# A change to a kernel

A Trainium2 kernel in Tile. Each change is traced through the code before it is run; then its result is given, and at the end why.

## The inputs

From the reference program:

~~~python
D_MODEL = 2048
BATCH = 1
SEQ = 256
DEPTH = 2
N_MIXERS = 2
NORM_EPS = 1e-6
S5_GROUP = 16
S5_GROUPS = D_MODEL // S5_GROUP
S5_STATE = 64
S5_CHUNK = 1024
HEAD_DIM = 64
N_HEADS = D_MODEL // HEAD_DIM
KV_HEADS = N_HEADS // 8
GROUP = N_HEADS // KV_HEADS
Q_DIM = N_HEADS * HEAD_DIM
KV_DIM = KV_HEADS * HEAD_DIM
QKV_DIM = Q_DIM + 2 * KV_DIM
WINDOW = 128
ATTN_BLOCK = 128
D_FF = ((8 * D_MODEL // 3 + 255) // 256) * 256
kernel_name = "hybrid_s5_swa_sink_alibi_swiglu"
_drawn_inputs = setup_inputs
def setup_inputs(seed: int = 0) -> dict:
    key = jax.random.key(seed)
    ks = jax.random.split(key, 20)
    n_a = (DEPTH + 1) // 2
    n_b = DEPTH // 2
    nrm = jax.random.normal
    f32 = jnp.float32
    x = nrm(ks[0], (BATCH, SEQ, D_MODEL), f32)
    norm_mix = 1.0 + 0.02 * nrm(ks[1], (DEPTH, D_MODEL), f32)
    s5_a_re = -0.5 * jnp.exp(0.05 * nrm(ks[2], (n_a, S5_GROUPS, S5_STATE), f32))
    s5_a_im = math.pi * jnp.arange(S5_STATE, dtype=f32)[None, None, :] + 0.02 * nrm(ks[3], (n_a, S5_GROUPS, S5_STATE), f32)
    s5_log_step = jax.random.uniform(ks[4], (n_a, S5_GROUPS), f32, minval=math.log(1e-3), maxval=math.log(1e-1))
    s5_b_re = nrm(ks[5], (n_a, S5_GROUPS, S5_STATE, S5_GROUP), f32) * (2 * S5_GROUP) ** -0.5
    s5_b_im = nrm(ks[6], (n_a, S5_GROUPS, S5_STATE, S5_GROUP), f32) * (2 * S5_GROUP) ** -0.5
    s5_c_re = nrm(ks[7], (n_a, S5_GROUPS, S5_GROUP, S5_STATE), f32) * S5_STATE ** -0.5
    s5_c_im = nrm(ks[8], (n_a, S5_GROUPS, S5_GROUP, S5_STATE), f32) * S5_STATE ** -0.5
    s5_d = nrm(ks[9], (n_a, D_MODEL), f32)
    s5_w_glu = nrm(ks[10], (n_a, D_MODEL, 2 * D_MODEL), f32) * D_MODEL ** -0.5
    attn_w_qkv = nrm(ks[11], (n_b, D_MODEL, QKV_DIM), f32) * D_MODEL ** -0.5
    attn_b_qkv = 0.02 * nrm(ks[12], (n_b, QKV_DIM), f32)
    attn_sinks = 0.5 * nrm(ks[13], (n_b, N_HEADS), f32)
    attn_w_o = nrm(ks[14], (n_b, Q_DIM, D_MODEL), f32) * Q_DIM ** -0.5
    norm_ffn = 1.0 + 0.02 * nrm(ks[15], (DEPTH, D_MODEL), f32)
    ffn_w_gate = nrm(ks[16], (DEPTH, D_MODEL, D_FF), f32) * D_MODEL ** -0.5
    ffn_w_up = nrm(ks[17], (DEPTH, D_MODEL, D_FF), f32) * D_MODEL ** -0.5
    ffn_w_down = nrm(ks[18], (DEPTH, D_FF, D_MODEL), f32) * D_FF ** -0.5
    norm_final = 1.0 + 0.02 * nrm(ks[19], (D_MODEL,), f32)
    return {"x": x, "norm_mix": norm_mix, "s5_a_re": s5_a_re, "s5_a_im": s5_a_im,
            "s5_log_step": s5_log_step, "s5_b_re": s5_b_re, "s5_b_im": s5_b_im,
            "s5_c_re": s5_c_re, "s5_c_im": s5_c_im, "s5_d": s5_d, "s5_w_glu": s5_w_glu,
            "attn_w_qkv": attn_w_qkv, "attn_b_qkv": attn_b_qkv, "attn_sinks": attn_sinks,
            "attn_w_o": attn_w_o, "norm_ffn": norm_ffn, "ffn_w_gate": ffn_w_gate,
            "ffn_w_up": ffn_w_up, "ffn_w_down": ffn_w_down, "norm_final": norm_final}
def setup_inputs(seed=0):
    import zlib
    import numpy as np
    out = dict(_drawn_inputs(seed))
    spreads = {}
    factors = {'norm_mix': 4.409,
     's5_a_re': 8.0,
     'attn_b_qkv': 3.699,
     'norm_ffn': 2.814,
     'norm_final': 2.913}
    for name, (base, spread) in spreads.items():
        noise = np.random.default_rng([zlib.crc32(name.encode()), seed]).standard_normal(out[name].shape)
        drawn = base * np.exp(spread * noise) if base else spread * noise
        out[name] = __import__('jax').numpy.asarray(drawn.astype(out[name].dtype))
    for name, factor in factors.items():
        out[name] = (out[name] * factor).astype(out[name].dtype)
    return out
~~~

## The kernel

This version passes the check below. Parts that the changes do not touch are left out, as marked.

~~~python
from contextlib import ExitStack
import concourse.bass as bass
import concourse.tile as tile
from concourse import mybir
from concourse._compat import with_exitstack
from concourse.masks import make_identity
F32 = mybir.dt.float32
F32R = mybir.dt.float32r
I32 = mybir.dt.int32
AF = mybir.ActivationFunctionType
ALU = mybir.AluOpType
AX = mybir.AxisListType
PSUM = bass.MemoryType.PSUM
P = 128
D = 2048
T = 256
KT = D // P
NCH = D // 512
EPS = 1e-6
FF = 5632
FFC = FF // 512
FF_GROUPS = ((0, 1, 2), (3, 4, 5), (6, 7, 8), (9, 10))
G = 128
NS = 64
GC = 16
L = 4
NK = T // L
PAIRS = G // 2
HEADS = 32
HD = 64
WIN = 128
NEG = -1.0e30
MAGIC = 12582912.0
SIN_C = (-1.66666666e-01, 8.33333097e-03, -1.98408609e-04, 2.75252571e-06, -2.38889893e-08)
COS_C = (-0.5, 4.16666665e-02, -1.38888842e-03, 2.48010396e-05, -2.75246582e-07, 1.99073248e-09)
EXP_C = (1.0, 0.5, 0.16666415, 0.04166635, 0.00837516, 0.00139411)
def bc(ap, axis, n):
    v = ap.unsqueeze(axis)
    shape = list(v.shape)
    shape[axis] = n
    return v.to_broadcast(shape)
# ... lines 42 to 48 left out
):
    nc = tc.nc
    V, S, PL, PE = nc.vector, nc.scalar, nc.gpsimd, nc.tensor
    uid = [0]
    def nm(s):
        uid[0] += 1
        return f"{s}_{uid[0]}"
    x = x[0]
    out = out[0]
    cp = ctx.enter_context(tc.tile_pool(name="cp", bufs=1))
    pp = ctx.enter_context(tc.tile_pool(name="pp", bufs=4))
    def turned_tile(name):
        return pp.tile([P, 2, 4, T], F32R, tag="b8", name=nm(name))
    def normed_tile(name):
        return wp.tile([P, 2, 4, T], F32R, tag="xt", name=nm(name), bufs=4)
    class Weights:
        def __init__(self):
            self.src, self.raw, self.hl = [], [], []
            self.pools = []
            self.used = 0
        def add(self, ap):
            self.src.append(ap)
        def load(self, upto):
            while len(self.raw) < min(upto, len(self.src)):
                i = len(self.raw)
                t = pp.tile([P, 4, 512], F32, tag="raw", name=nm("raw"), bufs=2)
                nc.sync.dma_start(t, self.src[i].rearrange("(a p) n -> p a n", p=P))
                self.raw.append(t)
        def split(self, upto):
            while len(self.hl) < min(upto, len(self.src)):
                i = len(self.hl)
                self.load(i + 1)
                pool, n = self.pools[0]
                if len(self.pools) > 1:
                    at = i % sum(n for _, n in self.pools)
                    for pool, n in self.pools:
                        if at < n:
                            break
                        at -= n
                hi = pool.tile([P, 4, 512], F32R, tag="wh", name=nm("wh"), bufs=n)
                lo = pool.tile([P, 4, 512], F32R, tag="wl", name=nm("wl"), bufs=n)
                S.activation(hi, self.raw[i], AF.Copy)
                V.tensor_tensor(lo, self.raw[i], hi.bitcast(F32), op=ALU.subtract)
                self.hl.append((hi, lo))
        def next(self):
            i = self.used
            self.used += 1
            self.split(i + 3)
            self.load(i + 5)
            return self.hl[i]
    W = Weights()
# ... lines 100 to 103 left out
    def add_ffn(i):
        def gu(c):
            for w in (w_gate, w_up):
                for q in range(4):
                    W.add(w[i, 512 * q : 512 * (q + 1), 512 * c : 512 * (c + 1)])
        def down(g):
            for n in range(NCH):
                for c in FF_GROUPS[g]:
                    W.add(w_down[i, 512 * c : 512 * (c + 1), 512 * n : 512 * (n + 1)])
        ffn_order(gu, down)
    def ffn_order(gu, down):
        done = 0
        for g, chunks in enumerate(FF_GROUPS):
            for n, c in enumerate(chunks):
                gu(c)
                if n == 0 and g > 0:
                    down(g - 1)
        down(len(FF_GROUPS) - 1)
    add_ffn(0)
    for c in (4, 0, 1, 2, 3):
# ... lines 124 to 129 left out
    ident = cp.tile([P, P], F32, name="ident")
    make_identity(nc, ident)
    def s5():
        gt = []
        st = ExitStack()
        with st:
            sp = st.enter_context(tc.tile_pool(name="s5", bufs=1))
            ps = st.enter_context(tc.tile_pool(name="s5ps", bufs=8, space=PSUM))
            def big(shape, name):
                return sp.tile(shape, F32, tag="b8", name=nm(name), bufs=12)
            def lent(shape, name):
                return pp.tile(shape, F32, tag="b8", name=nm(name))
            def bank(shape, name="ps"):
                return ps.tile(shape, F32, tag="ps", name=nm(name))
            early = ExitStack()
            vst = ExitStack()
            vp = vst.enter_context(tc.tile_pool(name="s5v", bufs=1, side="right"))
            ep = early.enter_context(tc.tile_pool(name="s5early", bufs=1))
            are = ep.tile([G, NS], F32, name="are")
            aim = ep.tile([G, NS], F32, name="aim")
            ls = ep.tile([G, 1], F32, name="ls")
            gn = ep.tile([G, GC], F32, name="gn")
            nc.sync.dma_start(ls, log_step[0].unsqueeze(1))
            nc.scalar.dma_start(are, a_re[0])
            nc.sync.dma_start(aim, a_im[0])
            xv = x.rearrange("(k j) d -> k j d", j=L)
            xk = [big([NK, D], "xk") for _ in range(L)]
            Bn = lent([G, 2, NS, GC], "Bn")
            Cn = lent([G, GC, 2, NS], "Cn")
            nc.scalar.dma_start(gn, norm_mix[0].rearrange("(g c) -> g c", c=GC))
            nc.sync.dma_start(xk[0], xv[:, 0, :])
            nc.sync.dma_start(xk[1], xv[:, 1, :])
            nc.sync.dma_start(Bn[:, 0], b_re[0])
            nc.sync.dma_start(xk[2], xv[:, 2, :])
            nc.sync.dma_start(Bn[:, 1], b_im[0])
            nc.sync.dma_start(xk[3], xv[:, 3, :])
            drow = sp.tile([PAIRS, 32], F32, name="drow")
            grow_ = sp.tile([PAIRS, 32], F32, name="grow_")
            nc.sync.dma_start(drow, d_skip[0].rearrange("(a b) -> a b", b=32))
            nc.sync.dma_start(grow_, norm_mix[0].rearrange("(a b) -> a b", b=32))
            nc.sync.dma_start(Cn[:, :, 0], c_re[0])
            nc.sync.dma_start(Cn[:, :, 1], c_im[0])
            W.load(2)
            one = sp.tile([P, 1], F32, name="one")
            V.memset(one, 1.0)
            warm = sp.tile([P, 2], F32, name="warm")
            S.activation(warm[:, 0:1], one, AF.Sqrt)
            io = ep.tile([P, 1], I32, name="io")
            PL.iota(io, pattern=[[0, 1]], base=0, channel_multiplier=1)
            ib = ep.tile([P, 1], I32, name="ib")
            V.tensor_scalar(ib, io, 4, 1, ALU.logical_shift_right, ALU.bitwise_and)
            mask = sp.tile([P, 2], F32, name="mask")
            V.tensor_copy(mask[:, 1:2], ib)
            V.tensor_scalar(mask[:, 0:1], mask[:, 1:2], -1.0, 1.0, ALU.mult, ALU.add)
            sgn = sp.tile([P, 1], F32, name="sgn")
            V.memset(sgn[:NS], 1.0)
            V.memset(sgn[NS:], -1.0)
            def lay(nat, name, sign):
                o = big([P, G, GC], name)
                for c4 in range(0, GC, 4):
                    pt = bank([P, 4, G])
                    for c in range(4):
                        PE.transpose(pt[:, c], nat(c4 + c), ident)
                    S.activation(o[:, :, c4 : c4 + 4], pt.rearrange("p c g -> p g c"), AF.Copy, scale=sign)
                return o
            def swapped(a, name, s0, s1):
                o = big([P, G, GC], name)
                V.tensor_scalar(o[:NS], a[NS:], s0, None, ALU.mult)
                V.tensor_scalar(o[NS:], a[:NS], s1, None, ALU.mult)
                return o
            ssq = sp.tile([NK, L], F32, name="ssq")
            for j in range(L):
                junk = big([NK, D], "junk")
                S.activation(junk, xk[j], AF.Square, accum_out=ssq[:, j : j + 1])
            for ri in range(2):
                PL.tensor_tensor(Bn[:, ri], Bn[:, ri], bc(gn, 1, NS), op=ALU.mult)
            B1 = lay(lambda c: Bn.rearrange("p r s c -> p (r s) c")[:, :, c], "B1", 1.0)
            n_small = [0]
            def small(shape, dt=F32):
                n_small[0] += 1
                return ep.tile(shape, dt, name=f"sm{n_small[0]}")
            def exp(t, shape):
                a, n, r, p = small(shape), small(shape), small(shape), small(shape)
                V.tensor_scalar(a, t, -87.0, 88.0, ALU.max, ALU.min)
                V.tensor_scalar(n, a, 1.4426950408889634, MAGIC, ALU.mult, ALU.add)
                V.tensor_scalar(n, n, MAGIC, None, ALU.subtract)
                V.scalar_tensor_tensor(r, n, -0.693359375, a, ALU.mult, ALU.add)
                V.scalar_tensor_tensor(r, n, 2.12194440e-4, r, ALU.mult, ALU.add)
                V.tensor_scalar(p, r, EXP_C[-1], None, ALU.mult)
                for c in EXP_C[-2::-1]:
                    V.scalar_tensor_tensor(p, p, c, r, ALU.add, ALU.mult)
                e = small(shape, I32)
                V.tensor_scalar(e, n, 127.0, 8388608.0, ALU.add, ALU.mult)
                V.scalar_tensor_tensor(p, p, 1.0, e.bitcast(F32), ALU.add, ALU.mult)
# ... lines 224 to 245 left out
            LP = ep.tile([G, L, 2, NS], F32, name="LP")
# ... lines 247 to 249 left out
            def cmul(o, a, b, n):
                br = bc(b[:, 0, 0], 1, n)
                bi = bc(b[:, 0, 1], 1, n)
                t = ep.tile([G, L, NS], F32, tag="cm", name=nm("cm"), bufs=2)[:, :n]
                u = ep.tile([G, L, NS], F32, tag="cm", name=nm("cm"), bufs=2)[:, :n]
                V.tensor_tensor(o[:, :, 0], a[:, :, 0], br, op=ALU.mult)
                V.tensor_tensor(t, a[:, :, 1], bi, op=ALU.mult)
                V.tensor_tensor(o[:, :, 1], a[:, :, 1], br, op=ALU.mult)
                V.tensor_tensor(u, a[:, :, 0], bi, op=ALU.mult)
                V.tensor_tensor(o[:, :, 0], o[:, :, 0], t, op=ALU.subtract)
                V.tensor_tensor(o[:, :, 1], o[:, :, 1], u, op=ALU.add)
            r0 = rms_scale(sp, ssq, [NK, L])
            XQ = ep.tile([G, L, 2, NS], F32, name="XQ")
# ... lines 263 to 266 left out
            V.reciprocal(iv, den)
            V.tensor_scalar(nr, LP[:, 0, 0], -1.0, None, ALU.add)
            cmul(LP[:, 1:2], LP[:, 0:1], LP[:, 0:1], 1)
            V.tensor_tensor(u, LP[:, 0, 1], aim, op=ALU.mult)
# ... lines 271 to 278 left out
            cmul(XQ[:, 2::-1], LP[:, 0:3], XQ[:, 3:4], 3)
            B2 = swapped(B1, "B2", -1.0, 1.0)
            XQT = sp.tile([P, L, 2, G], F32, name="XQT")
            LPT = sp.tile([P, L, 2, G], F32, name="LPT")
            for src, dst in ((XQ, XQT), (LP, LPT)):
                two = ep.tile([G, L, 2, 2, NS], F32, tag="two", name=nm("two"), bufs=2)
                for hf in range(2):
                    v = src.rearrange("p l r s -> p (l r) s")[:, 4 * hf : 4 * hf + 4]
                    (S.copy if hf else V.tensor_copy)(
                        two.rearrange("p l r e s -> p (l r) e s")[:, 4 * hf : 4 * hf + 4], bc(v, 2, 2)
                    )
                for hf in range(2):
                    pt = bank([P, 2, 2, G])
                    for a in range(2):
                        for ri in range(2):
                            PE.transpose(pt[:, a, ri], two[:, 2 * hf + a, ri].rearrange("p e s -> p (e s)"), ident)
                    (S.copy if hf else V.tensor_copy)(dst[:, 2 * hf : 2 * hf + 2], pt)
            U = []
            def tokens(q):
                xs = big([NK, 16, L, 32], "xs")
                for j in range(L):
                    S.activation(
                        xs[:, :, j], xk[j][:, 512 * q : 512 * q + 512].rearrange("p (a b) -> p a b", b=32),
                        AF.Copy, scale=r0[:, j : j + 1],
                    )
                u = big([P, 16, 2, NK], "U")
                for b in range(2):
                    pu = bank([P, 8, NK])
                    for i in range(8):
                        PE.transpose(pu[:, i], xs[:, 8 * b + i].rearrange("p j b -> p (j b)"), ident[:NK, :NK])
                    S.activation(u[:, 8 * b : 8 * b + 8, 0], pu, AF.Copy, scale=mask[:, 0:1])
                    V.tensor_scalar(u[:, 8 * b : 8 * b + 8, 1], pu, mask[:, 1:2], None, ALU.mult)
                U.append(u)
            for q in range(2):
                tokens(q)
            drows = sp.tile([PAIRS, L, 32], F32, name="drows")
            PL.tensor_tensor(drow, drow, grow_, op=ALU.mult)
            PL.tensor_copy(drows, bc(drow, 1, L))
            cols = sp.tile([P, PAIRS], F32, name="cols")
            pc = bank([P, PAIRS])
            PE.transpose(pc, drows.rearrange("p j b -> p (j b)"), ident[:PAIRS, :PAIRS])
            V.tensor_copy(cols, pc)
            early.close()
            lp = st.enter_context(tc.tile_pool(name="s5late", bufs=1))
            Vt = [vp.tile([P, NK, 2, 32], F32, name=f"V{hf}") for hf in range(2)]
            X = []
            def turned_x(q, b):
                px = bank([P, 4, P], "px")
                for i in range(4):
                    PE.transpose(px[:, i], X[q][:, 4 * b + i].rearrange("p j b -> p (j b)"), ident)
                xt = lp.tile([P, 4, P], F32, tag="xt", name=nm("xt"), bufs=3)
                S.copy(xt, px)
                return xt
            def added(q, b, xt):
                pv = bank([P, 4, 2, NK], "pv")
                for i in range(4):
                    PE.matmul(pv[:, i], xt[:, i], U[q][:, 4 * b + i].rearrange("p g k -> p (g k)"),
                              start=True, stop=True)
                p0 = 16 * (q % 2) + 4 * b
                for g2 in range(2):
                    for ri in range(2):
                        (V.tensor_copy if g2 and ri else S.copy)(
                            Vt[q // 2][g2 * NS : (g2 + 1) * NS, :, ri, p0 : p0 + 4].rearrange("p k a -> p a k"),
                            pv[ri * NS : (ri + 1) * NS, :, g2],
                        )
            ahead = []
            for q in range(4):
                gs = slice(32 * q, 32 * q + 32)
                X.append(lent([P, 16, L, 32], "X"))
                tmp = big([P, 16, L, 32], "tmp")
                for o, ri, b, eng in ((tmp, 1, B2, PL), (X[q], 0, B1, V)):
                    for j in range(L):
                        eng.tensor_tensor(
                            o[:, :, j].rearrange("p a (g c) -> p a g c", g=2),
                            bc(XQT[:, j, ri, gs].rearrange("p (a g) -> p a g", g=2), 3, GC),
                            b[:, gs].rearrange("p (a g) c -> p a g c", g=2), op=ALU.mult,
                        )
                V.tensor_tensor(X[q], X[q], tmp, op=ALU.add)
                if q == 0:
                    tokens(2)
                    tokens(3)
                if q == 1:
                    C1 = lay(lambda c: Cn[:, c].rearrange("p r s -> p (r s)"), "C1", sgn)
                for b in range(4):
                    ahead.append((q, b, turned_x(q, b)))
                    if len(ahead) > 1:
                        added(*ahead.pop(0))
            added(*ahead.pop(0))
            C2 = swapped(C1, "C2", 1.0, -1.0)
            WS = sp.tile([P, 2, 2, 2, 32], F32, name="WS")
            for g2 in range(2):
                pr = slice(g2 * NS, (g2 + 1) * NS)
                for ri in range(2):
                    V.tensor_copy(WS[pr, 0, ri], LPT[pr, 3, 0, g2::2].rearrange("p (h a) -> p h a", h=2))
                V.tensor_copy(WS[pr, 1, 0], LPT[pr, 3, 1, g2::2].rearrange("p (h a) -> p h a", h=2))
                V.tensor_scalar(
                    WS[pr, 1, 1], LPT[pr, 3, 1, g2::2].rearrange("p (h a) -> p h a", h=2), -1.0, None, ALU.mult
                )
            tc.keep_in_program_order(S.activation(warm[:, 1:2], one, AF.Gelu_apprx_tanh))
            KO = lp.tile([P, PAIRS, GC], F32, name="KO")
            for q in range(4):
                pk = bank([P, 16, 32], "pk")
                for i in range(16):
                    PE.matmul(
                        pk[:, i], X[q][:, i].rearrange("p j b -> p (j b)"),
                        C1[:, 32 * q + 2 * i : 32 * q + 2 * i + 2, :], start=True, stop=True,
                    )
                ko = KO[:, 16 * q : 16 * q + 16]
                k1 = lp.tile([P, 16, GC], F32, tag="k1", name=nm("k1"), bufs=2)
                S.activation(ko, pk[:, :, 0:GC], AF.Copy, scale=mask[:, 0:1])
                S.activation(k1, pk[:, :, GC : 2 * GC], AF.Copy, scale=mask[:, 1:2])
                PL.tensor_tensor(ko, ko, k1, op=ALU.add)
            idm = lp.tile([P, GC], F32, name="idm")
            PL.tensor_tensor(idm, ident[:, 96:112], ident[:, 112:128], op=ALU.add)
            dd = big([P, PAIRS, GC], "dd")
            r3 = slice(96, 128)
            PL.tensor_tensor(dd[r3], bc(cols[r3], 2, GC), bc(idm[r3], 1, PAIRS), op=ALU.mult)
            PL.tensor_tensor(KO[r3], KO[r3], dd[r3], op=ALU.add)
            M = []
            for hf in range(2):
                m = lent([P, 32, L, GC], "M")
                PL.memset(m, 0.0)
                for j in range(L):
                    for jj in range(j, L):
                        s_ = 3 - (jj - j)
                        S.copy(
                            m[32 * j : 32 * j + 32, :, jj, :],
                            KO[32 * s_ : 32 * s_ + 32, 32 * hf : 32 * hf + 32],
                        )
                M.append(m)
            py = []
            for m in range(8):
                py.append(bank([P, 4, 2, L * GC], "py"))
                for h in range(2):
                    for i in range(4):
                        pair = 8 * m + 4 * h + i
                        for g2 in range(2):
                            PE.matmul(
                                py[m][h * NK : (h + 1) * NK, i, g2], U[pair // 16][:, pair % 16, g2],
                                M[pair // 32][:, pair % 32].rearrange("p a b -> p (a b)"),
                                start=i == 0 and g2 == 0, stop=False,
                            )
            Tt = []
            for q in range(4):
                gs = slice(32 * q, 32 * q + 32)
                t_ = big([P, 32, L, GC], "T")
                tmp = big([P, 32, L, GC], "tmpT")
                lr = LPT[:, :, 0, gs].rearrange("p l g -> p g l")
                li = LPT[:, :, 1, gs].rearrange("p l g -> p g l")
                PL.tensor_tensor(t_, bc(C1[:, gs], 2, L), bc(lr, 3, GC), op=ALU.mult)
                PL.tensor_tensor(tmp, bc(C2[:, gs], 2, L), bc(li, 3, GC), op=ALU.mult)
                PL.tensor_tensor(t_, t_, tmp, op=ALU.add)
                Tt.append(t_)
            St = [None] * 4
            for k in range(NK):
                if k:
                    for hf in range(2):
                        a = Vt[hf][:, k - 1]
                        v = Vt[hf][:, k]
                        t_ = lp.tile([P, 2, 2, 32], F32, tag="sc", name=nm("sc"), bufs=4)
# ... lines 439 to 441 left out
                if k in (31, 47, 57, 63):
                    k0 = {31: 0, 47: 32, 57: 48, 63: 58}[k]
                    k1 = min(k, NK - 2) + 1
                    for q in range(4):
                        if k == 31:
                            St[q] = big([P, 16, 2, NK], "S")
                            PL.memset(St[q][:, :, :, 0:1], 0.0)
                        for g2 in range(2):
                            for ri in range(2):
                                eng = V.tensor_copy if k == 63 and ri else S.copy
                                eng(
                                    St[q][ri * NS : (ri + 1) * NS, :, g2, k0 + 1 : k1 + 1],
                                    Vt[q // 2][
                                        g2 * NS : (g2 + 1) * NS, k0:k1, ri, 16 * (q % 2) : 16 * (q % 2) + 16
                                    ].rearrange("p k a -> p a k"),
                                )
            vst.close()
            W.pools.append((ctx.enter_context(tc.tile_pool(name="w0", bufs=1, side="right")), 2))
            W.split(2)
            def turned(m, y):
                pt = bank([P, L, 2, NK], "pt")
                for j in range(L):
                    PE.transpose(pt[:, j], y[:, j].rearrange("p g c -> p (g c)"), ident)
                if m % 2 == 0:
                    gt.append(turned_tile("gt"))
                a0 = 2 * (m % 2)
                hi = gt[-1][:, 0, a0 : a0 + 2].rearrange("p h (k j) -> p h k j", j=L)
                lo = gt[-1][:, 1, a0 : a0 + 2].rearrange("p h (k j) -> p h k j", j=L)
                for h in range(2):
                    v = pt[:, :, h].rearrange("p j k -> p k j")
                    S.copy(hi[:, h], v)
                    V.tensor_tensor(lo[:, h], v, hi[:, h].bitcast(F32), op=ALU.subtract)
            last = None
            for m in range(8):
                for h in range(2):
                    for i in range(4):
                        pair = 8 * m + 4 * h + i
                        q, pq = pair // 16, pair % 16
                        for g2 in range(2):
                            PE.matmul(
                                py[m][h * NK : (h + 1) * NK, i, g2], St[q][:, pq, g2],
                                Tt[q][:, 2 * pq + g2].rearrange("p a b -> p (a b)"),
                                start=False, stop=i == 3 and g2 == 1,
                            )
                y = lp.tile([P, L, 8, GC], F32, tag="y", name=nm("y"), bufs=3)
                S.activation(
                    y.rearrange("p j g c -> p g j c"), py[m].rearrange("p a b (j c) -> p (a b) j c", j=L),
                    AF.Gelu_apprx_tanh,
                )
                if last:
                    turned(*last)
                last = (m, y)
            turned(*last)
        return gt
    def rms_scale(pool, ssq, shape):
        v = pool.tile(shape, F32, tag="rv", name=nm("rv"), bufs=2)
        s = pool.tile(shape, F32, tag="rs", name=nm("rs"), bufs=2)
        y = pool.tile(shape, F32, tag="ry", name=nm("ry"), bufs=2)
        t = pool.tile(shape, F32, tag="rt", name=nm("rt"), bufs=2)
        V.tensor_scalar(v, ssq, 1.0 / D, EPS, ALU.mult, ALU.add)
        S.activation(s, v, AF.Sqrt)
        V.reciprocal(y, s)
        V.tensor_tensor(t, y, y, op=ALU.mult)
        V.scalar_tensor_tensor(t, t, -0.5, v, ALU.mult, ALU.mult)
        V.scalar_tensor_tensor(y, t, 1.5, y, ALU.add, ALU.mult)
        return y
    left = []
    def linear(xt, n_pieces=None):
        n_pieces = n_pieces or len(xt)
        acc = [pacc.tile([P, 512], F32, tag="acc", name=nm("acc")) for _ in range(2)]
# ... lines 512 to 526 left out
    def normed(n, g):
        o = normed_tile("xT")
        for a in range(4):
            kt = 4 * n + a
            pt = ptr.tile([P, 2, P], F32, tag="tr", name=nm("tr"))
            for t in range(2):
                PE.transpose(pt[:, t], h[t][:, kt * P : (kt + 1) * P], ident)
            v = pt.rearrange("p t c -> p (t c)")
            gc = gcol[:, g, kt : kt + 1]
            S.activation(o[:, 0, a], v, AF.Copy, scale=gc)
            V.scalar_tensor_tensor(o[:, 1, a], v, gc, o[:, 0, a].bitcast(F32), ALU.mult, ALU.subtract)
        return o
    class Norm:
        def __init__(self, g):
            self.g = g
            self.ssq = wp.tile([P, 2, NCH], F32, tag="ssq", name=nm("ssq"), bufs=2)
            self.xt = [None] * NCH
        def chunk(self, n):
            for t in range(2):
                junk = wp.tile([P, 512], F32, tag="junk", name=nm("junk"), bufs=2)
                S.activation(
                    junk, h[t][:, 512 * n : 512 * n + 512], AF.Square, accum_out=self.ssq[:, t, n : n + 1]
                )
            if self.g is not None:
                left.append(lambda: self.xt.__setitem__(n, normed(n, self.g)))
        def scale(self):
            s = wp.tile([P, 2], F32, tag="ss", name=nm("ss"), bufs=2)
            V.tensor_reduce(s, self.ssq, AX.X, ALU.add)
            return rms_scale(wp, s, [P, 2])
    def tmp2(name, bufs=4):
        return wp.tile([P, 512], F32, tag=name, name=nm(name), bufs=bufs)
    def glu(norm):
        for c in range(NCH):
            pa = linear(gt)
            pb = linear(gt)
            for t in range(2):
                hc = h[t][:, 512 * c : 512 * c + 512]
                sg = tmp2("act")
                S.activation(sg, pb[t], AF.Sigmoid)
                V.tensor_tensor(sg, pa[t], sg, op=ALU.mult)
                V.tensor_tensor(hc, hc, sg, op=ALU.add)
            norm.chunk(c)
    def swiglu(norm, out_norm):
        ht = {}
        r = [None]
        def turned(c, hm):
            o = turned_tile("hT")
            for t in range(2):
                pt = ptr.tile([P, 4, P], F32, tag="tr", name=nm("tr"))
                for a in range(4):
                    PE.transpose(pt[:, a], hm[t][:, a * P : (a + 1) * P], ident)
                ts_ = slice(t * P, (t + 1) * P)
                S.copy(o[:, 0, :, ts_], pt)
                V.tensor_tensor(o[:, 1, :, ts_], pt, o[:, 0, :, ts_].bitcast(F32), op=ALU.subtract)
            ht[c] = o
# ... lines 582 to 594 left out
        def down(g):
            xt = Later(ht, FF_GROUPS[g])
            for n in range(NCH):
                acc = linear(xt, len(FF_GROUPS[g]))
                for t in range(2):
                    hc = h[t][:, 512 * n : 512 * n + 512]
                    V.tensor_tensor(hc, hc, acc[t], op=ALU.add)
                if g == len(FF_GROUPS) - 1:
                    out_norm.chunk(n)
        ffn_order(gu, down)
    class Later:
        def __init__(self, d, keys):
            self.d, self.keys = d, keys
        def __getitem__(self, i):
            return self.d[self.keys[i]]
    def attention(norm, out_norm):
        with tc.tile_pool(name="at", bufs=1) as ap:
            ji = ap.tile([P, 384], I32, name="ji")
            PL.iota(ji[:, 0:128], pattern=[[1, 128]], base=0, channel_multiplier=-1)
            PL.iota(ji[:, 128:384], pattern=[[1, 256]], base=-WIN, channel_multiplier=-1)
            nd = ap.tile([P, 384], F32, name="nd")
# ... lines 616 to 622 left out
            sk = ap.tile([P, HEADS], F32, name="sk")
            nc.gpsimd.dma_start(sk, sinks[0].unsqueeze(0).to_broadcast([P, HEADS]))
            def bias(c):
                b = ap.tile([P, 512], F32, tag="bias", name=nm("bias"), bufs=2)
                nc.gpsimd.dma_start(b, b_qkv[0, 512 * c : 512 * c + 512].unsqueeze(0).to_broadcast([P, 512]))
                return b
            acc = linear(norm.xt)
            r = norm.scale()
            r8 = ap.tile([P, 2], F32, name="r8")
            V.tensor_scalar(r8, r, HD ** -0.5, None, ALU.mult)
            b = bias(4)
            kv = ap.tile([P, 2, 512], F32, name="kv")
            for t in range(2):
                V.scalar_tensor_tensor(kv[:, t], acc[t], r[:, t : t + 1], b, ALU.mult, ALU.add)
            kT = ap.tile([P, 4, 2, P], F32, name="kT")
            def turn_k():
                for t in range(2):
                    pt = ptr.tile([HD, 4, P], F32, tag="tr", name=nm("tr"))
                    for c in range(4):
                        PE.transpose(pt[:, c], kv[:, t, HD * c : HD * c + HD], ident)
                    S.copy(kT[:HD, :, t], pt)
                    V.tensor_copy(kT[HD:, :, t], pt)
            left.append(turn_k)
            ot = []
            def heads(c, q):
                st = {}
                def turn_q():
                    st["qT"] = ap.tile([P, 4, 2, P], F32, tag="qT", name=nm("qT"), bufs=2)
                    for t in range(2):
                        pt = ptr.tile([P, 4, P], F32, tag="tr", name=nm("tr"))
                        for a in range(4):
                            PE.transpose(pt[:, a], q[:, t, a * P : (a + 1) * P], ident)
                        (S.copy if t else V.tensor_copy)(st["qT"][:, :, t], pt)
                    ot.append(turned_tile("oT"))
                def scores(g4):
                    s = ap.tile([P, 4, 384], F32, tag="sc", name=nm("sc"), bufs=2)
                    mx = ap.tile([P, 4, 2], F32, tag="mx", name=nm("mx"), bufs=2)
                    for i in range(4):
# ... lines 661 to 663 left out
                        sp_ = pat.tile([P, 384], F32, tag="at", name=nm("at"))
# ... lines 665 to 674 left out
                    es = ap.tile([P, 4, 2], F32, tag="es", name=nm("es"), bufs=2)
                    V.tensor_tensor(es, mx, skb, op=ALU.add)
                    S.activation(es, es, AF.Exp)
                    sm = ap.tile([P, 4, 2], F32, tag="sm", name=nm("sm"), bufs=2)
# ... lines 679 to 688 left out
                def values(g4):
                    s = st[g4]
                    for pr in range(2):
                        po = pat.tile([P, 2, P], F32, tag="at", name=nm("po"))
                        for e in range(2):
                            i = 2 * pr + e
                            pt = ptr.tile([P, 3, P], F32, tag="tr", name=nm("tr"))
                            for b3 in range(3):
                                PE.transpose(pt[:, b3], s[:, i, b3 * P : (b3 + 1) * P], ident)
                            pT = ap.tile([P, 3, P], F32, tag="pT", name=nm("pT"), bufs=3)
# ... lines 699 to 709 left out
            for c in range(4):
# ... lines 711 to 713 left out
                q = ap.tile([P, 2, 512], F32, tag="q", name=nm("q"), bufs=2)
# ... lines 715 to 724 left out
    wp = ctx.enter_context(tc.tile_pool(name="wp", bufs=1))
    pacc = ctx.enter_context(tc.tile_pool(name="pacc", bufs=4, space=PSUM))
    ptr = ctx.enter_context(tc.tile_pool(name="ptr", bufs=2, space=PSUM))
    pat = ctx.enter_context(tc.tile_pool(name="pat", bufs=2, space=PSUM))
    W.pools.append((wp, 1))
    h = [wp.tile([P, D], F32, name=f"h{t}") for t in range(2)]
    for t in range(2):
        nc.scalar.dma_start(h[t], x[t * P : (t + 1) * P, :])
    grow = wp.tile([3 * KT, P], F32, name="grow")
    for i, v in enumerate((norm_ffn[0], norm_mix[1], norm_ffn[1])):
        nc.scalar.dma_start(grow[i * KT : (i + 1) * KT], v.rearrange("(a p) -> a p", p=P))
    gcol = wp.tile([P, 3, KT], F32, name="gcol")
    pg_ = ptr.tile([P, 3 * KT], F32, tag="tr", name=nm("tr"))
    PE.transpose(pg_, grow, ident[: 3 * KT, : 3 * KT])
    V.tensor_copy(gcol.rearrange("p a b -> p (a b)"), pg_)
    def dump():
        for t in range(2):
            nc.sync.dma_start(out[t * P : (t + 1) * P, :], h[t])
    n0 = Norm(0)
    glu(n0)
    if stage == "h1":
        left.clear()
        return dump()
    n1 = Norm(1)
    swiglu(n0, n1)
    if stage == "h2":
        left.clear()
        return dump()
    n2 = Norm(2)
    attention(n1, n2)
# ... lines 755 to 760 left out
    nf = pp.tile([P, D], F32, tag="b8", name="nf")
# ... lines 762 to 765 left out
_INS = ["x", "norm_mix", "s5_a_re", "s5_a_im", "s5_log_step", "s5_b_re", "s5_b_im", "s5_c_re", "s5_c_im",
        "s5_d", "s5_w_glu", "attn_w_qkv", "attn_b_qkv", "attn_sinks", "attn_w_o", "norm_ffn",
        "ffn_w_gate", "ffn_w_up", "ffn_w_down", "norm_final"]
_OUTS = [((1, 256, 2048), "float32")]
def kernel(**inputs):
# ... lines 771 to 777 left out
    for name in _INS:
        a = _np.ascontiguousarray(inputs[name])
        arrays[f"in_{name}_dram"] = a
        args.append(nc.dram_tensor(f"in_{name}_dram", a.shape, _mybir.dt.from_np(a.dtype), kind="ExternalInput").ap())
    for i, (shape, dtype) in enumerate(_OUTS):
        dt = _mybir.dt.from_np(_np.dtype(dtype))
        args.append(nc.dram_tensor(f"out_{i}_dram", shape, dt, kind="ExternalOutput").ap())
# ... lines 785 to 789 left out
~~~

## The check

Each version is built for the chip and then run in the instruction-level simulator with its race detector on. The run must end, and the outputs must be finite and agree with the reference within bounds. A version can fail by a data race, a semaphore race, a deadlock, NaN or inf, wrong values, a read of memory that it has not written, or a refusal by the build. The simulator fills memory that was never written with NaN and refuses most reads of bytes that still belong to an earlier tile. Tile gives a tile its slot at its first write; tiles of one tag take their slots in the order in which the code first writes them, while other ready work may be reordered; a deadlock over slots is found when the kernel is built.

## Change 1, to the kernel above

~~~diff
--- before.py
+++ after.py
@@ -129,6 +129,7 @@
     add_ffn(1)
     ident = cp.tile([P, P], F32, name="ident")
     make_identity(nc, ident)
+    gcol = cp.tile([P, 3, KT], F32, name="gcol")
     def s5():
         gt = []
         st = ExitStack()
@@ -153,16 +154,19 @@
             nc.scalar.dma_start(are, a_re[0])
             nc.sync.dma_start(aim, a_im[0])
             xv = x.rearrange("(k j) d -> k j d", j=L)
-            xk = [big([NK, D], "xk") for _ in range(L)]
+            xk = [big([P, D // 2], "xk") for _ in range(L)]
+            def load_x(j):
+                for ph in range(2):
+                    nc.sync.dma_start(xk[j][ph * NK : (ph + 1) * NK], xv[:, j, ph * (D // 2) : (ph + 1) * (D // 2)])
             Bn = lent([G, 2, NS, GC], "Bn")
             Cn = lent([G, GC, 2, NS], "Cn")
             nc.scalar.dma_start(gn, norm_mix[0].rearrange("(g c) -> g c", c=GC))
-            nc.sync.dma_start(xk[0], xv[:, 0, :])
-            nc.sync.dma_start(xk[1], xv[:, 1, :])
+            load_x(0)
+            load_x(1)
             nc.sync.dma_start(Bn[:, 0], b_re[0])
-            nc.sync.dma_start(xk[2], xv[:, 2, :])
+            load_x(2)
             nc.sync.dma_start(Bn[:, 1], b_im[0])
-            nc.sync.dma_start(xk[3], xv[:, 3, :])
+            load_x(3)
             drow = sp.tile([PAIRS, 32], F32, name="drow")
             grow_ = sp.tile([PAIRS, 32], F32, name="grow_")
             nc.sync.dma_start(drow, d_skip[0].rearrange("(a b) -> a b", b=32))
@@ -197,13 +201,24 @@
                 V.tensor_scalar(o[:NS], a[NS:], s0, None, ALU.mult)
                 V.tensor_scalar(o[NS:], a[:NS], s1, None, ALU.mult)
                 return o
-            ssq = sp.tile([NK, L], F32, name="ssq")
+            ssq = sp.tile([P, L], F32, name="ssq")
             for j in range(L):
-                junk = big([NK, D], "junk")
+                junk = big([P, D // 2], "junk")
                 S.activation(junk, xk[j], AF.Square, accum_out=ssq[:, j : j + 1])
+            both = sp.tile([P, 2, NK], F32, name="both")
+            for ph in range(2):
+                PL.tensor_tensor(both[:, ph], ident[:, :NK], ident[:, NK:], op=ALU.add)
+            pss = bank([P, L])
+            PE.matmul(pss, both.rearrange("p a b -> p (a b)"), ssq, start=True, stop=True)
             for ri in range(2):
                 PL.tensor_tensor(Bn[:, ri], Bn[:, ri], bc(gn, 1, NS), op=ALU.mult)
             B1 = lay(lambda c: Bn.rearrange("p r s c -> p (r s) c")[:, :, c], "B1", 1.0)
+            grow = ep.tile([3 * KT, P], F32, name="grow")
+            for i, v in enumerate((norm_ffn[0], norm_mix[1], norm_ffn[1])):
+                nc.scalar.dma_start(grow[i * KT : (i + 1) * KT], v.rearrange("(a p) -> a p", p=P))
+            pg = bank([P, 3 * KT])
+            PE.transpose(pg, grow, ident[: 3 * KT, : 3 * KT])
+            S.copy(gcol.rearrange("p a b -> p (a b)"), pg)
             n_small = [0]
             def small(shape, dt=F32):
                 n_small[0] += 1
@@ -258,7 +273,7 @@
                 V.tensor_tensor(u, a[:, :, 0], bi, op=ALU.mult)
                 V.tensor_tensor(o[:, :, 0], o[:, :, 0], t, op=ALU.subtract)
                 V.tensor_tensor(o[:, :, 1], o[:, :, 1], u, op=ALU.add)
-            r0 = rms_scale(sp, ssq, [NK, L])
+            r0 = rms_scale(sp, pss, [P, L])
             XQ = ep.tile([G, L, 2, NS], F32, name="XQ")
             nr, den, iv, u, w = (small(sh) for _ in range(5))
             V.tensor_tensor(den, are, are, op=ALU.mult)
@@ -293,31 +308,30 @@
                         for ri in range(2):
                             PE.transpose(pt[:, a, ri], two[:, 2 * hf + a, ri].rearrange("p e s -> p (e s)"), ident)
                     (S.copy if hf else V.tensor_copy)(dst[:, 2 * hf : 2 * hf + 2], pt)
-            U = []
-            def tokens(q):
-                xs = big([NK, 16, L, 32], "xs")
-                for j in range(L):
-                    S.activation(
-                        xs[:, :, j], xk[j][:, 512 * q : 512 * q + 512].rearrange("p (a b) -> p a b", b=32),
-                        AF.Copy, scale=r0[:, j : j + 1],
-                    )
-                u = big([P, 16, 2, NK], "U")
+            U, xs = [], []
+            def tokens(t):
+                if t % 2 == 0:
+                    xs.append(big([P, 16, L, 32], "xs"))
+                    for j in range(L):
+                        S.activation(
+                            xs[-1][:, :, j],
+                            xk[j][:, 256 * t : 256 * t + 512].rearrange("p (a b) -> p a b", b=32),
+                            AF.Copy, scale=r0[:, j : j + 1],
+                        )
+                u = big([P, 2, 8, 2, NK], "U")
                 for b in range(2):
-                    pu = bank([P, 8, NK])
-                    for i in range(8):
-                        PE.transpose(pu[:, i], xs[:, 8 * b + i].rearrange("p j b -> p (j b)"), ident[:NK, :NK])
-                    S.activation(u[:, 8 * b : 8 * b + 8, 0], pu, AF.Copy, scale=mask[:, 0:1])
-                    V.tensor_scalar(u[:, 8 * b : 8 * b + 8, 1], pu, mask[:, 1:2], None, ALU.mult)
-                U.append(u)
-            for q in range(2):
-                tokens(q)
-            drows = sp.tile([PAIRS, L, 32], F32, name="drows")
-            PL.tensor_tensor(drow, drow, grow_, op=ALU.mult)
-            PL.tensor_copy(drows, bc(drow, 1, L))
-            cols = sp.tile([P, PAIRS], F32, name="cols")
-            pc = bank([P, PAIRS])
-            PE.transpose(pc, drows.rearrange("p j b -> p (j b)"), ident[:PAIRS, :PAIRS])
-            V.tensor_copy(cols, pc)
+                    pu = bank([P, 4, 2, NK])
+                    for i in range(4):
+                        PE.transpose(
+                            pu[:, i], xs[-1][:, 8 * (t % 2) + 4 * b + i].rearrange("p j b -> p (j b)"), ident
+                        )
+                    v = pu.rearrange("p a h k -> p h a k")
+                    S.activation(u[:, :, 4 * b : 4 * b + 4, 0], v, AF.Copy, scale=mask[:, 0:1])
+                    V.tensor_scalar(u[:, :, 4 * b : 4 * b + 4, 1], v, mask[:, 1:2], None, ALU.mult)
+                U.append(u.rearrange("p h a g k -> p (h a) g k"))
+            def at(pair):
+                return pair % 32 // 8, pair // 32 * 8 + pair % 8
+            tokens(0)
             early.close()
             lp = st.enter_context(tc.tile_pool(name="s5late", bufs=1))
             Vt = [vp.tile([P, NK, 2, 32], F32, name=f"V{hf}") for hf in range(2)]
@@ -329,42 +343,45 @@
                 xt = lp.tile([P, 4, P], F32, tag="xt", name=nm("xt"), bufs=3)
                 S.copy(xt, px)
                 return xt
-            def added(q, b, xt):
+            def added(t, b, xt):
                 pv = bank([P, 4, 2, NK], "pv")
                 for i in range(4):
-                    PE.matmul(pv[:, i], xt[:, i], U[q][:, 4 * b + i].rearrange("p g k -> p (g k)"),
+                    PE.matmul(pv[:, i], xt[:, i], U[t][:, 4 * b + i].rearrange("p g k -> p (g k)"),
                               start=True, stop=True)
-                p0 = 16 * (q % 2) + 4 * b
+                p0 = 8 * t + 4 * (b % 2)
                 for g2 in range(2):
                     for ri in range(2):
                         (V.tensor_copy if g2 and ri else S.copy)(
-                            Vt[q // 2][g2 * NS : (g2 + 1) * NS, :, ri, p0 : p0 + 4].rearrange("p k a -> p a k"),
+                            Vt[b // 2][g2 * NS : (g2 + 1) * NS, :, ri, p0 : p0 + 4].rearrange("p k a -> p a k"),
                             pv[ri * NS : (ri + 1) * NS, :, g2],
                         )
+            def split_groups(ap, t):
+                v = ap.rearrange("p (h g) -> p h g", h=2) if len(ap.shape) == 2 else ap.rearrange(
+                    "p (h g) c -> p h g c", h=2)
+                return v[:, :, 16 * t : 16 * t + 16]
             ahead = []
-            for q in range(4):
-                gs = slice(32 * q, 32 * q + 32)
+            for t in range(4):
                 X.append(lent([P, 16, L, 32], "X"))
                 tmp = big([P, 16, L, 32], "tmp")
-                for o, ri, b, eng in ((tmp, 1, B2, PL), (X[q], 0, B1, V)):
+                for o, ri, b, eng in ((tmp, 1, B2, PL), (X[t], 0, B1, V)):
                     for j in range(L):
                         eng.tensor_tensor(
-                            o[:, :, j].rearrange("p a (g c) -> p a g c", g=2),
-                            bc(XQT[:, j, ri, gs].rearrange("p (a g) -> p a g", g=2), 3, GC),
-                            b[:, gs].rearrange("p (a g) c -> p a g c", g=2), op=ALU.mult,
+                            o[:, :, j].rearrange("p (h a) (g c) -> p h a g c", g=2, h=2),
+                            bc(split_groups(XQT[:, j, ri], t).rearrange("p h (a g) -> p h a g", g=2), 4, GC),
+                            split_groups(b, t).rearrange("p h (a g) c -> p h a g c", g=2), op=ALU.mult,
                         )
-                V.tensor_tensor(X[q], X[q], tmp, op=ALU.add)
-                if q == 0:
-                    tokens(2)
-                    tokens(3)
-                if q == 1:
-                    C1 = lay(lambda c: Cn[:, c].rearrange("p r s -> p (r s)"), "C1", sgn)
+                V.tensor_tensor(X[t], X[t], tmp, op=ALU.add)
+                if t < 3:
+                    tokens(t + 1)
                 for b in range(4):
-                    ahead.append((q, b, turned_x(q, b)))
+                    ahead.append((t, b, turned_x(t, b)))
                     if len(ahead) > 1:
                         added(*ahead.pop(0))
+            C1 = lay(lambda c: Cn[:, c].rearrange("p r s -> p (r s)"), "C1", sgn)
             added(*ahead.pop(0))
-            C2 = swapped(C1, "C2", 1.0, -1.0)
+            C2 = big([P, G, GC], "C2")
+            S.copy(C2[:NS], C1[NS:])
+            S.mul(C2[NS:], C1[:NS], -1.0)
             WS = sp.tile([P, 2, 2, 2, 32], F32, name="WS")
             for g2 in range(2):
                 pr = slice(g2 * NS, (g2 + 1) * NS)
@@ -375,35 +392,43 @@
                     WS[pr, 1, 1], LPT[pr, 3, 1, g2::2].rearrange("p (h a) -> p h a", h=2), -1.0, None, ALU.mult
                 )
             tc.keep_in_program_order(S.activation(warm[:, 1:2], one, AF.Gelu_apprx_tanh))
-            KO = lp.tile([P, PAIRS, GC], F32, name="KO")
-            for q in range(4):
+            drows = sp.tile([PAIRS, L, 32], F32, name="drows")
+            PL.tensor_tensor(drow, drow, grow_, op=ALU.mult)
+            PL.tensor_copy(drows, bc(drow, 1, L))
+            cols = sp.tile([P, PAIRS], F32, name="cols")
+            pc = bank([P, PAIRS])
+            PE.transpose(pc, drows.rearrange("p j b -> p (j b)"), ident[:PAIRS, :PAIRS])
+            V.tensor_copy(cols, pc)
+            KO = lp.tile([P, 4, 16, GC], F32, name="KO")
+            idm = lp.tile([P, GC], F32, name="idm")
+            PL.tensor_tensor(idm, ident[:, 96:112], ident[:, 112:128], op=ALU.add)
+            r3 = slice(96, 128)
+            for t in range(4):
                 pk = bank([P, 16, 32], "pk")
                 for i in range(16):
-                    PE.matmul(
-                        pk[:, i], X[q][:, i].rearrange("p j b -> p (j b)"),
-                        C1[:, 32 * q + 2 * i : 32 * q + 2 * i + 2, :], start=True, stop=True,
-                    )
-                ko = KO[:, 16 * q : 16 * q + 16]
+                    g0 = 2 * (32 * (i // 8) + 8 * t + i % 8)
+                    PE.matmul(pk[:, i], X[t][:, i].rearrange("p j b -> p (j b)"), C1[:, g0 : g0 + 2, :],
+                              start=True, stop=True)
                 k1 = lp.tile([P, 16, GC], F32, tag="k1", name=nm("k1"), bufs=2)
-                S.activation(ko, pk[:, :, 0:GC], AF.Copy, scale=mask[:, 0:1])
+                S.activation(KO[:, t], pk[:, :, 0:GC], AF.Copy, scale=mask[:, 0:1])
                 S.activation(k1, pk[:, :, GC : 2 * GC], AF.Copy, scale=mask[:, 1:2])
-                PL.tensor_tensor(ko, ko, k1, op=ALU.add)
-            idm = lp.tile([P, GC], F32, name="idm")
-            PL.tensor_tensor(idm, ident[:, 96:112], ident[:, 112:128], op=ALU.add)
-            dd = big([P, PAIRS, GC], "dd")
-            r3 = slice(96, 128)
-            PL.tensor_tensor(dd[r3], bc(cols[r3], 2, GC), bc(idm[r3], 1, PAIRS), op=ALU.mult)
-            PL.tensor_tensor(KO[r3], KO[r3], dd[r3], op=ALU.add)
+                PL.tensor_tensor(KO[:, t], KO[:, t], k1, op=ALU.add)
+                dd = lp.tile([P, 2, 8, GC], F32, tag="dd", name=nm("dd"), bufs=2)
+                PL.tensor_tensor(
+                    dd[r3], bc(cols.rearrange("p (h a) -> p h a", h=2)[r3, :, 8 * t : 8 * t + 8], 3, GC),
+                    bc(bc(idm[r3], 1, 8), 1, 2), op=ALU.mult,
+                )
+                PL.tensor_tensor(KO[r3, t], KO[r3, t], dd[r3].rearrange("p h a c -> p (h a) c"), op=ALU.add)
             M = []
             for hf in range(2):
-                m = lent([P, 32, L, GC], "M")
+                m = lent([P, 2, 16, L, GC], "M")
                 PL.memset(m, 0.0)
                 for j in range(L):
                     for jj in range(j, L):
                         s_ = 3 - (jj - j)
                         S.copy(
-                            m[32 * j : 32 * j + 32, :, jj, :],
-                            KO[32 * s_ : 32 * s_ + 32, 32 * hf : 32 * hf + 32],
+                            m[32 * j : 32 * j + 32, :, :, jj, :],
+                            KO[32 * s_ : 32 * s_ + 32, 2 * hf : 2 * hf + 2],
                         )
                 M.append(m)
             py = []
@@ -413,9 +438,10 @@
                     for i in range(4):
                         pair = 8 * m + 4 * h + i
                         for g2 in range(2):
+                            t, a = at(pair)
                             PE.matmul(
-                                py[m][h * NK : (h + 1) * NK, i, g2], U[pair // 16][:, pair % 16, g2],
-                                M[pair // 32][:, pair % 32].rearrange("p a b -> p (a b)"),
+                                py[m][h * NK : (h + 1) * NK, i, g2], U[t][:, a, g2],
+                                M[t // 2][:, t % 2, a].rearrange("p a b -> p (a b)"),
                                 start=i == 0 and g2 == 0, stop=False,
                             )
             Tt = []
@@ -457,7 +483,6 @@
                                 )
             vst.close()
             W.pools.append((ctx.enter_context(tc.tile_pool(name="w0", bufs=1, side="right")), 2))
-            W.split(2)
             def turned(m, y):
                 pt = bank([P, L, 2, NK], "pt")
                 for j in range(L):
@@ -483,11 +508,13 @@
                                 Tt[q][:, 2 * pq + g2].rearrange("p a b -> p (a b)"),
                                 start=False, stop=i == 3 and g2 == 1,
                             )
-                y = lp.tile([P, L, 8, GC], F32, tag="y", name=nm("y"), bufs=3)
+                y = big([P, L, 8, GC], "y")
                 S.activation(
                     y.rearrange("p j g c -> p g j c"), py[m].rearrange("p a b (j c) -> p (a b) j c", j=L),
                     AF.Gelu_apprx_tanh,
                 )
+                if m in (3, 5):
+                    W.split(1 + m // 4)
                 if last:
                     turned(*last)
                 last = (m, y)
@@ -730,13 +757,6 @@
     h = [wp.tile([P, D], F32, name=f"h{t}") for t in range(2)]
     for t in range(2):
         nc.scalar.dma_start(h[t], x[t * P : (t + 1) * P, :])
-    grow = wp.tile([3 * KT, P], F32, name="grow")
-    for i, v in enumerate((norm_ffn[0], norm_mix[1], norm_ffn[1])):
-        nc.scalar.dma_start(grow[i * KT : (i + 1) * KT], v.rearrange("(a p) -> a p", p=P))
-    gcol = wp.tile([P, 3, KT], F32, name="gcol")
-    pg_ = ptr.tile([P, 3 * KT], F32, tag="tr", name=nm("tr"))
-    PE.transpose(pg_, grow, ident[: 3 * KT, : 3 * KT])
-    V.tensor_copy(gcol.rearrange("p a b -> p (a b)"), pg_)
     def dump():
         for t in range(2):
             nc.sync.dma_start(out[t * P : (t + 1) * P, :], h[t])
~~~

### Trace

1. The hunks in order.
 - `gcol` moves to pool `cp`.
 - `xk` becomes `[P, 1024]`, filled by two half-partition DMAs in `load_x`.
 - `ssq` becomes `[P, L]`; `both`, a `pss` matmul bank, `grow` in `ep` and a `pg` bank are new.
 - `rms_scale` reads `pss`.
 - `tokens` uses 128 partitions and keeps one `xs` per two calls; `at` is new; only `tokens(0)` precedes `early.close()`; the `drows`/`cols` block moves down.
 - `added` is re-indexed, and the X loop is re-indexed through `split_groups`.
 - `C1 = lay(...)` moves from `if q == 1` to after the loop; C2 is made on S.
 - KO becomes `[P, 4, 16, GC]`, and `dd` moves to `lp` with two bufs.
 - M is reshaped, and `py` uses `at`.
 - `W.split(2)` leaves its place for calls at m 3 and 5; `y` goes to tag `b8` of `sp`.
 - The old `grow`/`gcol` block is removed.

2. Input halves. `load_x(j)` writes partitions 0-63 with columns 0-1023 and 64-127 with 1024-2047, so all 128 partitions are written. Each `AF.Square` sums half a row. `both` column m is `ident[:, m%64] + ident[:, 64 + m%64]`, so the matmul gives every partition p the value ssq[p%64] + ssq[p%64+64], the whole row sum. Both `both[:, ph]` halves are written by PL from `ident` before the matmul. PL touches only SBUF here. `V.tensor_scalar(v, ssq, ...)` with `pss` and `V.scalar_tensor_tensor(t, t, -0.5, v, ...)` have at most one PSUM tensor input. These values are right.

3. `gcol`: `grow` has 48 rows, filled by three 16-row DMAs, and is transposed to `[128, 48]`. `S.copy` writes all 48 columns of `gcol` before `normed` reads them. The `cp` tile costs 192 bytes per partition. Closed.

4. Token indices. For t=0, xs takes local columns 0-511 of each half, and blocks 0-7 give pairs 0-7 (low half) and 32-39 (high half). For t=1 it uses blocks 8-15, pairs 8-15 and 40-47. For t=2, `256 * t` is 512; t=3 again uses blocks 8-15 of that xs, pairs 24-31 and 56-63. A transpose of `[128, 128]` yields h-major columns, so `pu[:, i]` is `[2, NK]`. `at(37)` gives t = 5 // 8 = 0 and a = 8 + 5 = 13, which is high-half block 5, pair 37. It agrees.

5. `added`: b=0,1 are low pairs and b=2,3 are high pairs; `Vt[b // 2]` with p0 = 8t + 4(b%2) matches. At t=3, b=3 it is Vt[1], 28..31, pairs 60-63. M uses `M[t // 2][:, t % 2, a]`, and `2 * hf : 2 * hf + 2` in KO covers the same t. KO's `g0` at t=3, i=15 is 2*(32+24+7)=126. It agrees.

6. X-loop operand dimensions. The views are written with four free dimensions. In the output h and a merge (steps 1024 and 128 elements); in XQT a and g merge; in B, a, g and c merge. Each operand reduces to three or fewer free dimensions, although whether the builder reduces them is not printed. No refusal follows from the printed lines.

7. Slots of `sp` tag `b8`, 12 bufs. First writes: xk ×4, junk ×4, B1, B2, xs0, U0, tmp0, U1, tmp1, xs1, U2, tmp2, U3, tmp3, C1, C2. Counting xk ×4, B1, B2, U0, U1, tmp1, xs1 and U2 as live at the write of U2 gives eleven. At the end T ×4, S ×4 and y leave room. This tag alone does not starve.

8. Slots of `pp` tag `b8`, 4 bufs, used by `lent`. First writes in code order: Bn, Cn, X0, X1, X2, X3, M0, M1. Do six tiles fit before M? Bn is last read by the B1 `lay`, so X2 can take its slot. X0 is still read by `PE.matmul(pk[:, i], X[t][:, i]...)` in the KO loop, after C1; X1 and X2 likewise. So X3 can take only the slot of Cn. In the kernel above, Cn was read out at `if q == 1`, before X2 and X3.

9. Where is Cn read now? Only in `C1 = lay(lambda c: Cn[:, c]...)`, after the whole t loop. X0, X1, X2 and Cn hold four slots when `X[3]` is to be first written by V. That write needs Cn's release, and therefore the sixteen transposes of `lay`. Could those be run early, as ready work?

10. `lay` writes `pt = bank([P, 4, G])`, tag `ps`, 8 bufs. In code order, the `px` banks of `turned_x(3, 0)` to `turned_x(3, 3)` come before those banks. Tiles of one tag are first written in code order, so `pt` must wait for the first write of `px` for (3, 0). That write is `PE.transpose(px[:, i], X[q][:, 4 * b + i]...)` with q=3, which reads X3. The ring is: X3's write waits for Cn's slot; Cn's release waits for `lay`'s transposes; their bank waits for `px` of (3, 0); that `px` waits for X3. Free banks do not break it, since the order of first writes holds whatever the count.

11. Could another tile of `pp` `b8` be released instead? The KO reads of X0 to X2 need C1 itself, which `lay` produces, so they only lengthen the ring. `lent` passes no `bufs`, and the pool has `bufs=4`. The `raw` tiles are another tag. The ring has no way out.

12. Remaining places. `C2[:NS]` and `C2[NS:]` are written on S from both halves of C1, with the same signs as before. `dd[r3]` is written and read only on partitions 96-127. `cols` is computed before the KO loop. Moving `W.split` leaves two pairs of `w0` split, at m 3 and 5, after `W.pools.append`. Partition starts 0, 32, 64 and 96 are kept. Nothing here fails earlier.

13. Weighing. The index rewrites and the row sum hold. The unresolved item is the operand dimensions of step 6, which is only possible. The ring of steps 8 to 11 depends on no timing and is present on every schedule, and such a slot cycle is found at the build. The forecast is a deadlock, with X3 waiting for Cn's slot while the C1 transposes sit behind X3's own banks.

Verdict before the run: it deadlocks (chance of passing: 4 in 100).

### Result

The version deadlocked.

~~~text
DeadlockException: Deadlock detected!
Tile raw_301_1862 (needed by I-1863, InstDMACopy from kernel.py::75) is waiting for a slot of tag 'raw' of pool 'pp' (bufs=2); all of that tag's slots are held by raw_7_109, raw_8_111.
Tile X_92_624 (needed by I-630, InstTensorTensor from kernel.py::368) is waiting for a slot of tag 'b8' of pool 'pp' (bufs=4); all of that tag's slots are held by Cn_6_91, X_41_358, X_57_439, X_75_534.
If the tiles on a line above must be live at the same time, raise bufs= for their tag or give some of them another tag.
  line 805, in kernel: with _tile.TileContext(nc) as tc:
~~~

## Trying a fix

Steps 8 to 11 found it: X_92_624 is `X[3]`, waiting on Cn_6_91, X_41_358, X_57_439 and X_75_534, the four `b8` slots of `pp`. The late C1 `lay` keeps Cn. It must be coded before the t=3 banks; t == 2 suffices.

~~~diff
--- before.py
+++ after.py
@@ -374,9 +374,10 @@
                 if t < 3:
                     tokens(t + 1)
+                if t == 2:
+                    C1 = lay(lambda c: Cn[:, c].rearrange("p r s -> p (r s)"), "C1", sgn)
                 for b in range(4):
                     ahead.append((t, b, turned_x(t, b)))
                     if len(ahead) > 1:
                         added(*ahead.pop(0))
-            C1 = lay(lambda c: Cn[:, c].rearrange("p r s -> p (r s)"), "C1", sgn)
             added(*ahead.pop(0))
             C2 = big([P, G, GC], "C2")
~~~

The four `pt` banks of `lay` now precede the `px` banks of t=2 and t=3, and need neither X3 nor its slot, so Cn is released before X3. In `sp`, C1 joins at most B1, B2, U0 to U3, xs1 and tmp2: nine of twelve slots. The raw wait should end once `W.split` is reached. What remains is a fault behind the deadlock, such as the operand dimensions. Chance of passing: 85 in 100.

The patched version passed the check.

The run confirms that the earlier C1 `lay` removes both waits. It was not made on a chip, and it proves no other hunk of the change alone. The patch cures the fault for the check. It gives up the placement of `lay` after the t loop, and C1 holds its slot in `sp` earlier. The start of the t == 3 pass, before the first write of `X[3]`, would also break the ring.

## Why change 1 failed

The deciding rule is one that the check states: tiles of one tag are first written in the order of the code. With it goes the rule that a slot is freed only after its tile's last use, here the last read of Cn. Before the change, `if q == 1` placed the C1 `lay` ahead of X2, X3 and the banks of their transposes, so Cn was read out without any need of X3.

On a chip. The build stops while the instructions are being ordered, so no program exists and nothing reaches a chip.

The trace in hindsight. Steps 8 to 11 decided it, and they hold. The recount agrees: six `lent` tiles before M against four slots, sixteen transposes in `lay`, `at(37)` = (0, 13), `g0` = 126.

Step 6 left open whether the operands with four free dimensions are accepted. The patched version keeps them and passes, so the build takes them. That pass also supports, in the simulator, the row sum of step 2, the indices of steps 4 and 5, and the moved `W.split` of step 12.

The trace did not foresee the other waiting line, for tag `raw`. It was a follower, since it went away with the ring while `W.split` kept its new place. The count of step 7 assumes that the left-out lines of `s5` allocate nothing more under that tag; for tag `b8` of `pp` the message itself names the four holders.

To carry over. When the last reader of a tile is moved past code that allocates from the same tag, count the live tiles against `bufs`. Then check whether anything that the moved reader waits for needs the slot it would free. Here the wait runs through its own PSUM banks, which come, in code order, after banks whose writers need that slot.
